# A change to a kernel

A Trainium2 kernel in raw Bass. Each change is traced through the code before it is run; then its result is given, and at the end why.

## The inputs

From the reference program:

~~~python
D_MODEL = 1024
BATCH = 1
SEQ = 256
DEPTH = 1
DEC_BATCH = 8
DEC_SEQ = 8
PAST_LEN = 1024
PAGE_SIZE = 128
D_HEAD = 64
MOBA_HEADS = 8
MOBA_BLOCK = 256
MOBA_TOPK = 3
NSA_HEADS = 8
NSA_KV_HEADS = 2
NSA_GROUP = NSA_HEADS // NSA_KV_HEADS
CMP_LEN = 32
CMP_STRIDE = 16
CMP_HIDDEN = 128
SLC_BLOCK = 64
SLC_TOPN = 16
WINDOW = 512
N_GROUPS = 4
EXPERTS_PER_GROUP = 8
N_EXPERTS = N_GROUPS * EXPERTS_PER_GROUP
D_EXPERT = 256
TOPK_IN_GROUP = 2
ROPE_THETA = 10000.0
EPS = 1e-6
Q_CHUNK = 128
TOKEN_BLOCK = 1024
NEG_INF = -1e30
BIG = 1e30
TINY = 1e-30
MOBA_WIDTH = MOBA_HEADS * D_HEAD
NSA_WIDTH = NSA_HEADS * D_HEAD
NSA_KV_WIDTH = NSA_KV_HEADS * D_HEAD
IN_SIZES = (MOBA_WIDTH,) * 3 + (NSA_WIDTH,) + (NSA_KV_WIDTH,) * 6 + (3 * NSA_HEADS, 2 * D_MODEL)
IN_COLS = sum(IN_SIZES)
kernel_name = 'hybrid_moba_nsa_hmoe_decode_step'
~~~

The reference program's inputs, by name, type and shape:

~~~text
x_prompt: float32 [1, 256, 1024]
x_sample: float32 [8, 8, 1024]
c_prompt: float32 [1, 1024]
c_sample: float32 [8, 1024]
cache_moba_k: float32 [1, 80, 128, 8, 64]
cache_moba_v: float32 [1, 80, 128, 8, 64]
cache_nsa_cmp_k: float32 [1, 80, 128, 2, 64]
cache_nsa_cmp_v: float32 [1, 80, 128, 2, 64]
cache_nsa_slc_k: float32 [1, 80, 128, 2, 64]
cache_nsa_slc_v: float32 [1, 80, 128, 2, 64]
state_nsa_win_k: float32 [1, 8, 512, 2, 64]
state_nsa_win_v: float32 [1, 8, 512, 2, 64]
page_table: int32 [8, 8]
w_ada: float32 [1, 1024, 6144]
b_ada: float32 [1, 6144]
norm_mix_g: float32 [1, 1024]
w_in: float32 [1, 1024, 4888]
pe_cmp_k: float32 [1, 32, 64]
w_cmp_k1: float32 [1, 2048, 128]
w_cmp_k2: float32 [1, 128, 64]
pe_cmp_v: float32 [1, 32, 64]
w_cmp_v1: float32 [1, 2048, 128]
w_cmp_v2: float32 [1, 128, 64]
w_br_a: float32 [1, 512, 1024]
w_br_b: float32 [1, 512, 1024]
w_out: float32 [1, 1024, 1024]
norm_ffn_g: float32 [1, 1024]
w_router_grp: float32 [1, 1024, 4]
w_router_exp: float32 [1, 1024, 32]
w_expert_in: float32 [1, 32, 1024, 512]
w_expert_out: float32 [1, 32, 256, 1024]
norm_final_g: float32 [1024]
~~~

## The kernel

This version passes the check below. Parts that the changes do not touch are left out, as marked.

~~~python
from contextlib import ExitStack
import concourse.bass as bass
from concourse import mybir
F32 = mybir.dt.float32
I32 = mybir.dt.int32
ALU = mybir.AluOpType
ACT = mybir.ActivationFunctionType
AX = mybir.AxisListType.X
P = 128
D = 1024
KD = D // P
NP_, NB, NQ = 256, 8, 8
NS = NB * NQ
N = NP_ + NS
# ... lines 15 to 22 left out
E = 32
EPS = 1e-6
# ... lines 25 to 44 left out
UNITS = 12
LAST = UNITS - 1
# ... lines 47 to 50 left out
BEHIND = {4: (0, 1), 5: (1, 1), 6: (3, 0), 7: (4, 1), 8: (6, 0), 9: (7, 1), 10: (9, 0), 11: (10, 1)}
NOWHERE = 1000000.0
WARM = 8
C_ID, C_ONE, C_HALF = 0, 128, 256
# ... lines 55 to 72 left out
V_B, V_G = 0, 48
# ... lines 74 to 79 left out
def build(nc, vec, x_t, pages, w_ada, w_in, w1, cmp_pages, k_pages, v_pages, win, w_br, w_out,
          w_ein, w_eout, consts, cond_of, win_state,
          o_y, o_kt, o_small, o_va, o_vs, o_zero, o_win, scratch, h_rows):
    with ExitStack() as ctx:
        def sem(name):
            return ctx.enter_context(nc.semaphore(name))
        TOTAL = 56200
        arena = ctx.enter_context(nc.sbuf_tensor("arena", [P, TOTAL], F32))
# ... lines 88 to 90 left out
        whole_i = ctx.enter_context(nc.sbuf_tensor("whole_tiles", [RT, E], I32))
        extra = ctx.enter_context(nc.sbuf_tensor("extra_tiles", [1, 1 + EXTRA], I32))
        page_row = ctx.enter_context(nc.sbuf_tensor("page_row", [1, NB * PAGES], I32))
        banks = [ctx.enter_context(nc.psum_tensor(f"bank{i}", [P, 512], F32)) for i in range(8)]
# ... lines 95 to 118 left out
        xT = keep(KD, N)
# ... lines 120 to 125 left out
        rstd = keep(N)
# ... lines 127 to 142 left out
        hT = xT
# ... lines 144 to 172 left out
        stP = [at(B + 3328 + 48 * k, 48) for k in range(4)]
        ptP = [at(B + 3520 + 1024 * k, 2, 384) for k in range(2)]
        ptC = [at(B + 4288 + 1024 * k, 256) for k in range(2)]
        pcn = vecs[:, V_W2K:V_W2K + 66]
        st = at(B + 3072, 64)
        pt = at(B, 6, 512)
        qz = [at(FREE, 2, 4, 32), at(B + 5568, 2, 4, 32)]
        qzb = [at(FREE + 256, 2, 64), at(B + 5824, 2, 64)]
        scales = at(B + 3136, 2, 4)
        osA, osB = at(B + 5952, 256), vcmp
        pen_e, pen_out = at(B + 3144, 16), at(B + 3160, 16)
        imp = at(B + 3176, 16)
        wbr_sb = at(A, 8, D)
        wo_sb = at(PJ, KD, D)
        assert PJ + 8192 <= A and A + 8192 <= A + 2 * UNIT
        scaled = mT[:, 8:16, :]
        cond_hot = cst[96:96 + NC, C_NEW:C_NEW + N]
        shift_rows = [cst[96:96 + NC, o:o + 512] for o in (C_TRI, C_COS)]
        cond_wide = cst[:, C_NEW:C_NEW + N]
        shift_wide = [cst[:, o:o + 512] for o in (C_TRI, C_COS)]
        shift_logits = cst[96:96 + NC, C_COS + 512:C_COS + 548]
        token_rstd = at(PJ + 1756, 4)
        sq2 = at(OT, KD, N)
        rt = PJ
        wtab, tokens = at(PJ + 2048, ALLU), at(FREE + 16 * ALLU, ALLU)
        hit, hitv = at(OT + 1024, 8, P), at(FREE, 8, 2 * ALLU)
        SPARE = PJ + 2048 + ALLU
        first_hit = at(SPARE, 8, P)
        ranked = at(SPARE + 1024, FREE_E, FREE_E)
        first_hitv = at(rt + 1870, 8, 3)
        hR = [at(o, D) for o in (MT, MT + 1024, OT, OT + 1024)]
        xeT = [at(MT + 2560 + D * k, KD, P) for k in range(2)]
        silS, actS = at(MT + 2048, 2, 256), at(MT + 4608, 2, 256)
        actT = at(OT + 2048, 2, 2, P)
        yeS = [at(o, D) for o in (OT + 1024, PJ, PJ + 1024, SPARE)]
# ... lines 208 to 213 stand in the diff
        wi2 = [at(M0 + o, 2, KD, 512) for o in (2 * PAIR + 4096, PAIR + 4096, 0)]
        sq3 = at(M0 + PAIR + 4096, KD, N)
        hits = [cst[:, o:o + N] for o in (C_TRI, C_COS)]
        LAST_BANKS = (0, 1, 3, 5, 2, 4, 6, 7)
        four_banks = [banks[k] for k in LAST_BANKS[0:4]]
        number = cst[:, C_SIN:C_SIN + N]
        def places_of(p):
            if p < 4 or p >= UNITS:
                return (0, 1) if p >= 3 else (2 * p, 2 * p + 1)
            return (5, 0, 1) if p % 2 else (2, 3, 4)
        def in_of(place):
            return wi2[place // 2][:, place % 2]
        def out_of(place):
            return wo2[place // 2][:, place % 2]
        def whole_loaded(p):
            return 16 + 48 * (p // 3) - (16 if p >= 3 and p % 3 == 0 else 0)
        ident = cst[:, C_ID:C_ID + 128]
        ones = cst[:, C_ONE:C_ONE + 128]
        cT = vecs[:, V_C:V_C + KD * NC].rearrange("p (k c) -> p k c", c=NC)
        gains = vecs[:, V_G:V_G + 3 * KD].rearrange("p (j k) -> p j k", k=KD)
        w2k, w2v = vecs[:, V_W2K:V_W2K + DH], vecs[:, V_W2V:V_W2V + DH]
        pe = vecs[:, V_PE:V_PE + 32].rearrange("p (v t) -> p v t", t=16)
        w_rt = vecs[:, V_WR:V_WR + KD * 36].rearrange("p (k n) -> p k n", n=36)
        idx = cst[:, C_IDX:C_IDX + 16]
        s_pg = sem("page_numbers_loaded_then_vectors_loaded_then_y_written")
        s_x, s_cst = sem("x_loaded"), sem("constants_loaded")
        s_w = [sem(f"weight_tile_loaded{k}") for k in range(3)]
        s_w1 = sem("cmp_value_weights_loaded")
        s_w1k, s_xc = sem("cmp_key_weights_loaded"), sem("cmp_pages_loaded_then_second_half_loaded")
        s_k = [sem(f"keys_loaded{g}") for g in range(2)]
        s_v = [sem(f"values_loaded{g}") for g in range(3)] + [sem("values_loaded3_then_second_half_of_out_weights")]
        s_wbr = [sem(f"branch_weights_loaded{h}") for h in range(2)]
        s_wo = [sem("out_weights_first_half_loaded"), s_v[3]]
        s_wi = [sem(f"expert_in_loaded{k}") for k in range(3)]
        s_wo2 = [sem(f"expert_out_loaded{k}") for k in range(3)]
# ... lines 249 to 262 left out
        s_cpx, s_cpt = sem("cmp_prompt_hid_out"), sem("cmp_prompt_hid_turned")
        s_cp, s_cpg, s_cp2, s_cpe = sem("cmp_prompt_hid"), sem("cmp_prompt_gelu"), sem("cmp_prompt_out"), sem("cmp_prompt_ready")
        s_cAB, s_cA = sem("cmp_products"), sem("cmp_odd_products_out")
        s_bd = sem("cond_padding_then_cmp_weight_sums_and_block_differences")
        s_cS, s_cg, s_c2, s_kcm = sem("cmp_hid_sum"), sem("cmp_gelu"), sem("cmp_out"), sem("cmp_ready")
        s_sc, s_max, s_exp = sem("p_scores"), sem("p_max"), sem("p_exp")
        s_fac, s_scD, s_scP = sem("p_factors"), sem("p_scaled_dve"), sem("p_scaled_pool")
        s_tr, s_ptA, s_ptD = sem("p_turned"), sem("p_probs_out_act"), sem("p_probs_out_dve")
        s_pv, s_oA, s_oD = sem("p_pv"), sem("p_out_moba"), sem("p_out_nsa")
        z_main, z_win = sem("s_page_scores"), sem("s_window_scores")
        z_qz, z_kd, z_small, z_sev = sem("q_blocks"), [sem(f"keys_used{g}") for g in range(2)], sem("s_scores"), sem("s_scores_out")
        z_cm, z_ce, z_pcn, z_imp = sem("cmp_max"), sem("cmp_exp"), sem("cmp_probs"), sem("cmp_group_sums")
        z_nm, z_ex, z_rr = sem("s_max"), sem("s_exp"), sem("s_scales")
        z_oA, z_oB, z_ot = sem("s_moba_rows_out"), sem("s_nsa_rows_out"), sem("s_out_turned")
        z_tr, z_tA, z_tD = sem("s_turned"), sem("s_turned_out_act"), sem("s_turned_out_dve")
        z_vd, z_oev = [sem(f"values_used{g}") for g in range(4)], sem("s_o_out")
        s_br, s_mg, s_op, s_x1 = sem("branch_proj"), sem("merged"), sem("out_proj"), sem("x1_chunk")
        s_sq2, s_ss2, s_u = sem("squares2"), sem("logits_and_square_sums"), sem("scaled_chunk")
        s_sh, s_she, s_rt = sem("shift_rows_turned"), sem("shift_rows_out"), sem("token_rstd_ready")
        s_lg, s_lc, s_le = sem("logits_turned"), sem("logit_diffs"), sem("logit_exps")
        s_tab, s_rows = sem("slot_tables"), sem("slot_tables_out")
        s_yt, s_hm = sem("out_rows_by_token"), sem("hits_of_unit_ready")
        s_m, s_pos = sem("chosen_and_hits"), sem("positions")
        s_hh = sem("first_rows_half_turned_then_first_hidden_half_then_second_rows_half_turned")
        s_ord = sem("experts_sorted_then_extra_tiles_ready")
        s_wh = [sem(f"expert_in_second_half_loaded{k}") for k in range(3)]
        s_ht, s_hr = sem("h_rows_turned"), sem("h_rows_ready")
        s_xt, s_xtA, s_xtD = sem("pair_rows_turned"), sem("pair_rows_out_act"), sem("pair_rows_out_dve")
        s_hd, s_sil, s_ac, s_at, s_atE = (sem("pair_hidden"), sem("pair_silu"), sem("pair_act"), sem("pair_act_turned"),
                                          sem("pair_act_out"))
        s_od, s_yA, s_yD = sem("pair_out"), sem("pair_out_act"), sem("pair_out_dve")
        s_xr = sem("x2_chunk_of_extra_pair")
        s_yx, s_xg = sem("extra_rows_by_token"), sem("extra_sample_rows_gated")
        s_x2, s_sq3, s_ss3, s_fin = (sem("x2_chunk"), sem("squares3"), sem("square_sums3"),
                                           sem("final_ready"))
        x_w = sem("extra_weights_loaded")
# ... lines 299 to 304 stand in the diff
                page_row[0:1, first:last], engines=(engine,), min_val=0, max_val=NPHYS - 1,
                skip_runtime_bounds_check_because="a page table holds numbers of pages of the cache")
            return numbers
        @block.sync
        def _(sp):
            sp.dma_start(page_row[:, :], pages).then_inc(s_pg, 16)
            sp.dma_start(w1_sb[0], w1[:, 0]).then_inc(s_w1k, 16)
            sp.dma_start(xT, x_t).then_inc(s_x, 16)
            sp.dma_start(cst[:, 0:C_FIRST], consts[:, 0:C_FIRST]).then_inc(s_cst, 16)
            sp.wait_ge(s_pg, 16)
            def page_of(b, p):
                return sp.value_load(page_row[0:1, b * PAGES + p:b * PAGES + p + 1], min_val=0, max_val=NPHYS - 1)
            def cmp_pages_of(half, first, last):
                for j in range(first, last):
                    pg = page_of(4 * half + j // PAGES, j % PAGES)
                    sp.dma_start(xc[:, j, :], cmp_pages[bass.ds(pg, 1), :, :].rearrange("o p n -> (o p) n"))\
                        .then_inc(s_xc, 16)
            def ring_used(kind, n):
                if kind == "a":
                    sp.wait_ge(s_ada, n + 1)
                elif n < T_TILES:
                    sp.wait_ge(s_proj, 4 * (n + 1))
                else:
                    sp.wait_ge(s_row, n - T_TILES + 5)
            def page_ids(i, b):
                return [page_of(2 * i + b, p) for p in range(PAGES)]
            def win_part(i, dst, w, s):
                for b in range(2):
                    sp.dma_start(dst[b][:, PAGES * 640:UNIT], win[w, 2 * i + b]).then_inc(s, 16)
            def part(i, g, pages_each, dst, src, w, s):
                if g == 0 and w == 1:
                    win_part(i, dst, w, s)
                for b in range(2):
                    for p in range(pages_each * g, pages_each * (g + 1)):
                        sp.dma_start(dst[b][:, p * 640:(p + 1) * 640],
                                     src[bass.ds(ids[i % 3][b][p], 1), :, :].rearrange("o p n -> (o p) n")).then_inc(s, 16)
# ... lines 341 to 365 left out
            def keys(i):
                for g in range(2):
                    if i:
                        sp.wait_ge(z_kd[g], i)
                    part(i, g, 4, kU, k_pages, 0, s_k[g])
# ... lines 371 to 374 left out
            def values(i):
                for g in range(4):
                    if i:
                        sp.wait_ge(z_vd[g], i)
                    part(i, g, 2, vU, v_pages, 1, s_v[g])
# ... lines 380 to 410 left out
            sp.dma_start(xT, x_t).then_inc(s_x, 16)
# ... lines 412 to 425 left out
            def half_in(p, of, part, which):
                s = s_wh[p % 3] if part else s_wi[p % 3]
                for u in which:
                    sp.dma_start(in_of(places_of(p)[u])[:, 4 * part:4 * part + 4].rearrange("p k n -> p (k n)"),
                                 w_ein[bass.ds(of[u], 1), :, 2048 * part:2048 * part + 2048].rearrange("o p n -> (o p) n"))\
                        .then_inc(s, 16)
            def unit_in(p, of, which):
                for part in range(2):
                    half_in(p, of, part, which)
# ... lines 435 to 462 left out
            for p in range(6, UNITS):
# ... lines 464 to 467 left out
                if p < LAST:
                    unit_out(p, of, (0, 1, 2))
                else:
                    for half, s in enumerate((s_wo2[LAST % 3], s_lw)):
# ... lines 472 to 490 left out
            for k in range(0, KD, 2):
                sp.wait_ge(s_fin, k + 2)
                sp.dma_start(o_y[:, k:k + 2, :], xT[:, k:k + 2, :]).then_inc(s_pg, 16)
# ... lines 494 to 497 left out
        def _(te):
# ... lines 499 to 526 left out
            def cmp_first(half, v, first, last):
                te.wait_ge(s_bd, 9 + 2 * v if half else 4 + 3 * v)
                for t in range(first, last):
# ... lines 530 to 533 left out
                if last == 8:
# ... lines 535 to 563 left out
            for f in range(WARM):
                if f == WARM // 2:
                    te.wait_ge(s_cst, 16)
                    te.wait_ge(s_sq, 1)
                    for k in range(KD):
                        m = mm(banks[5][:, 0:N], ones, sq[:, k, :], start=(k == 0), stop=(k == KD - 1))
# ... lines 570 to 621 left out
            for v in range(2):
                for g in range(2):
                    for t2 in range(2):
                        m = mm(banks[4][DH * t2:DH * (t2 + 1), P * (2 * v + g):P * (2 * v + g + 1)],
                               ident[:, DH * g:DH * (g + 1)], kvc[:, 3 * v, t2:NP_:2], start=True, stop=True)
# ... lines 627 to 640 left out
            mm(banks[4][:, 0:64], hp[0:64, :], ident[0:64, 0:64], start=True, stop=True).then_inc(s_cpt, 1)
# ... lines 642 to 664 left out
            def late_chunk(c, first, last):
# ... lines 666 to 669 left out
                elif first == 0:
                    te.wait_ge(s_pev, c)
                for k in range(first, last):
                    m = mm(banks[7][:, 0:N], ring[q][:, k, P * (c - LATE):P * (c - LATE + 1)], hT[:, k, :],
                           start=(k == 0), stop=(k == KD - 1))
                if last == KD:
# ... lines 676 to 692 left out
            def p_turn(n):
# ... lines 694 to 698 left out
                for u in range(2):
                    for j in range(3):
                        m = te.transpose(banks[4 + u][:, P * j:P * (j + 1)], sP[n % 4][:, u, P * j:P * (j + 1)], ident)
                if n % 3 == 2:
                    for c in range(2):
                        m = te.transpose(banks[4 + c][0:64, 384:512], sCm[(n // 3) % 2][:, c, :], ident)
# ... lines 705 to 818 left out
            def smp_turn(i):
                for j, n in enumerate((2, 2, 2, 3, 3, 3) if i else (1, 1, 2, 3, 3, 3)):
# ... lines 821 to 829 left out
                    for c in range(4):
                        if j < 5:
                            src = (sM_old, sM_old, sW, sS_old, sS_old)[j][:, (0, 512, 0, 0, 512)[j] + P * c:][:, 0:P]
                            m = te.transpose(bank[:, P * c:P * (c + 1)], src, ident)
                        else:
                            src = (sM_new, sS_new, sW[:, 512:576], pcn[:, 1:65])[c]
                            m = te.transpose(bank[0:64, P * c:P * (c + 1)], src, ident)
# ... lines 837 to 874 left out
            def smp_out_turn(i):
# ... lines 876 to 879 left out
                heads = ident.rearrange("p (f x n) -> p f x n", x=2, n=16)
# ... lines 881 to 883 left out
                te.transpose(banks[7][:, 128:256], osB, ident).then_inc(z_ot, 1)
# ... lines 885 to 902 left out
            for k in range(KD):
                mm(banks[7 - k // 4][96:96 + NC, P * (k % 4):P * (k % 4 + 1)], mod[:, 24 + k, :], ident, start=True, stop=True)
# ... lines 905 to 933 left out
            for k in range(KD):
# ... lines 935 to 937 left out
                m = mm(banks[0][64:P, 0:N], ones[:, 0:64], sq2[:, k, :], start=(k == 0), stop=(k == KD - 1))
            m.then_inc(s_ss2, 1)
            def turn_scaled(n):
                for c in range(4):
                    mm(banks[2 + n % 4][0:RT, P * c:P * (c + 1)], scaled[:, 4 * (n // 4) + c, RT * (n % 4):RT * (n % 4 + 1)], ident,
# ... lines 943 to 948 left out
            te.wait_ge(s_rms, 2)
            for t in range(4):
                m = te.transpose(banks[1][0:RT, 72 * t:72 * t + 65], rstd[0:65, RT * t:RT * (t + 1)], ident[0:65, 0:65])
# ... lines 952 to 955 left out
            def h_rows_of(first, last):
                for n in range(first, last):
# ... lines 958 to 964 left out
            for g in range(1, 5):
                mm(banks[1][0:RT, E * g:5 * E], ones[0:RT, 0:RT], chosen[:, 0:E * (5 - g)], start=(g == 1), stop=(g == 4))
# ... lines 967 to 970 left out
            def first_rows(t, half):
                for k in range(4):
                    m = mm(banks[half][:, P * k:P * (k + 1)], hR[t][0:RT, P * (4 * half + k):P * (4 * half + k + 1)], first_slots[0:RT, t, :],
                           start=(t == 0 and k == 0), stop=(t == 3 and k == 3))
                return m
            for t in range(4):
                te.wait_ge(s_m, 2 + t)
                te.wait_ge(s_hr, 1 + t)
                m = first_rows(t, 0)
            m.then_inc(s_hh, 1)
            te.wait_ge(s_m, 6)
            te.wait_ge(s_hr, 8)
            for j in range(8):
                m = mm(banks[3][:, 0:3], first_hit[0:RT, j, :], first_hitv[0:RT, j, :], start=(j == 0), stop=(j == 7))
            m.then_inc(s_tab, 1)
            def all_tables():
                te.wait_ge(s_m, 7)
                for j in range(8):
                    m = mm(banks[6][:, 0:2 * ALLU], hit[0:RT, j, :], hitv[0:RT, j, :], start=(j == 0), stop=(j == 7))
                m.then_inc(s_tab, 1)
            def turn_rows(p, halves=(0, 1)):
                if 0 in halves:
                    te.wait_ge(s_xl[p % 3], 16 * (p // 3 + (p % 3 > 0)))
                    te.wait_ge(s_xtA, p)
                if 1 in halves:
                    te.wait_ge(s_xtD, p)
                if p - 1 in BEHIND:
                    q, half = BEHIND[p - 1]
                    te.wait_ge(s_x2, 8 * q + 4 * half + 2)
                for k in (4 * h + c for h in halves for c in range(4)):
                    m = te.transpose(banks[k // 4][:, P * (k % 4):P * (k % 4 + 1)], xeS[p % 3][:, P * k:P * (k + 1)], ident)
                if 1 in halves:
                    m.then_inc(s_xt, 1)
                else:
                    m.then_inc(s_hh, 1)
            def tiles_of(p):
                turn = CAP * (p % 2)
                if 3 <= p < UNITS:
# ... lines 1009 to 1018 stand in the diff
            def hidden(p):
                te.wait_ge(s_xtA, p + 1)
                if p >= 4:
                    te.wait_ge(s_xtD, p + 1)
                if p in BEFORE:
                    by_token(*BEFORE[p])
                te.wait_ge(s_wi[p % 3], whole_loaded(p))
                if p >= 2:
                    te.wait_ge(s_ac, p)
                for k in range(KD):
                    if k == 4:
                        if p < 4:
                            te.wait_ge(s_xtD, p + 1)
                        if p in AMID:
                            by_token(*AMID[p])
                        if p >= 3:
                            te.wait_ge(s_wh[p % 3], whole_loaded(p) - 16)
                    for r, n, e in tiles_of(p):
# ... lines 1037 to 1043 stand in the diff
                    for r, n, e in tiles_of(0):
                        m = mm(banks[2][r:r + n, :], xeT[0][:, k, r:r + n], wi2[0][:, e, k, :], start=(k == 0), stop=(k == KD - 1))
                return m
            def turn_act(p):
                te.wait_ge(s_ac, p + 1)
                if p >= 2:
                    te.wait_ge(s_atE, p - 1)
                for j in range(2):
                    c = 256 * (p % 2) + P * j
                    m = te.transpose(banks[4][:, c:c + P], actS[:, p % 2, P * j:P * (j + 1)], ident)
                m.then_inc(s_at, 1)
            def unit_output(p, half):
                if half == 0:
                    te.wait_ge(s_wo2[p % 3], whole_loaded(p))
                    te.wait_ge(s_atE, p + 1)
                elif p == LAST:
                    te.wait_ge(s_lw, 48)
                if p:
                    te.wait_ge(s_yA if half == 0 else s_yD, p)
                for j in range(2):
                    for r, n, e in tiles_of(p):
                        m = mm(banks[6 + half][r:r + n, :], actT[:, p % 2, j, r:r + n], out_of(places_of(p)[e])[:, half, j, :],
                               start=(j == 0), stop=(j == 1))
                m.then_inc(s_od, 1)
            te.wait_ge(s_wi[0], 16)
            te.wait_ge(s_xtA, 1)
            first_hidden(0).then_inc(s_hh, 1)
            for t in range(4):
                m = first_rows(t, 1)
            m.then_inc(s_xt, 1)
            turn_rows(1, (0,))
            te.wait_ge(s_xtD, 1)
            first_hidden(1).then_inc(s_hd, 1)
            turn_rows(1, (1,))
            for p in range(1, 4):
                hidden(p)
                if p == 1:
                    turn_act(0)
                    all_tables()
                turn_rows(p + 1)
                if p == 1:
                    te.wait_ge(s_rows, 3)
                for half in range(2):
                    unit_output(p - 1, half)
                turn_act(p)
            for half in range(2):
                unit_output(3, half)
            for p in range(4, LAST):
                hidden(p)
                turn_act(p)
                turn_rows(p + 1)
                for half in range(2):
                    unit_output(p, half)
# ... lines 1097 to 1103 stand in the diff
                    te.wait_ge(s_hm, UNITS)
                for c in range(4 * half, 4 * half + 4):
                    te.wait_ge(s_x2, min(8 * LAST, 8 * LAST + c - 3))
# ... lines 1107 to 1116 stand in the diff
                turn_rows(p)
                te.wait_ge(x_w, 64 * (x + 1))
                te.wait_ge(s_xtA, p + 1)
                te.wait_ge(s_xtD, p + 1)
                te.wait_ge(s_ac, p)
                for k in range(KD):
                    for r, n, e in tiles_of(p):
                        m = mm(banks[2][r:r + n, :], xeT[p % 2][:, k, r:r + n], in_of(e)[:, k, :],
                               start=(k == 0), stop=(k == KD - 1))
                m.then_inc(s_hd, 1)
                turn_act(p)
                te.wait_ge(s_atE, p + 1)
                for half in range(2):
                    te.wait_ge(s_yA if half == 0 else s_yD, p)
                    for j in range(2):
                        for r, n, e in tiles_of(p):
                            m = mm(banks[6 + half][r:r + n, :], actT[:, p % 2, j, r:r + n], out_of(e)[:, half, j, :],
                                   start=(j == 0), stop=(j == 1))
                    m.then_inc(s_od, 1)
                te.wait_ge(s_hm, UNITS + x + 1)
                te.wait_ge(s_yA, p + 1)
                te.wait_ge(s_yD, p + 1)
                for c in range(KD):
                    if 8 * x + c:
                        te.wait_ge(s_xr, 8 * x + c)
                    mm(banks[5][:, 0:N], yeS[0][:, P * c:P * (c + 1)], hits[0], start=True, stop=True).then_inc(s_yx, 1)
                te.wait_ge(s_xr, 8 * (x + 1))
                if x + 1 < EXTRA // 2:
                    with te.If(n_extra > 2 * (x + 1)):
# ... lines 1146 to 1157 stand in the diff
                last_by_token(1)
                square_sums()
        @block.scalar
        def _(sc):
# ... lines 1162 to 1168 stand in the diff
                sc.wait_ge(s_cAB, 4 * half + 2 * v + 1)
                if n:
                    sc.wait_ge(s_cS, n)
                act(hO, banks[2 * v][:, 0:256].rearrange("p (x n) -> p x n", n=32), ACT.Copy).then_inc(s_cA, 1)
            def cmp_gelu(half, v):
                n = 2 * half + v
                sc.wait_ge(s_cS, n + 1)
                sc.wait_ge(s_pbv, 2)
                if half:
                    sc.wait_ge(s_c2, v + 1)
                act(gl[:, v].rearrange("p g b n -> p (g b n)"), hS.rearrange("p a n -> p (a n)"),
                    ACT.Gelu_apprx_tanh, bias=peb[:, v:v + 1]).then_inc(s_cg, 1)
            sc.wait_ge(s_pg, 16)
            first_pages = page_numbers(mybir.EngineType.Activation, 16, 32)
            for j, pg in enumerate(first_pages):
                sc.dma_start(xc[:, 16 + j, :], cmp_pages[bass.ds(pg, 1), :, :].rearrange("o p n -> (o p) n"))\
                    .then_inc(s_xc, 16)
            rms(1)
            sc.wait_ge(s_pg, 32)
            sc.wait_ge(s_bd, 1)
            act(condS[:, :, 0:NC], cT, ACT.Silu).then_inc(s_silu, 1)
            cmp_odd_out(0, 0)
            cmp_odd_out(0, 1)
            cmp_gelu(0, 0)
            sc.wait_ge(s_h, 1)
            for k in range(1, KD, 2):
                act(hT[:, k, 0:NP_], sq[:, k, 0:NP_], ACT.Identity, bias=mod[:, k, 0:1], scale=scl[:, 0, k, 0:1]).then_inc(s_silu, 1)
            cmp_gelu(0, 1)
            for c in range(ROT + 1):
                sc.wait_ge(s_proj, c + 1)
                if c == ROT:
                    act(kvc[:, 3, :], banks[c % 4][:, 0:N], ACT.Copy).then_inc(s_pev, 1)
                    break
                if c >= 3:
                    sc.wait_ge(s_rope, c - 2)
# ... lines 1204 to 1337 left out
            for k in range(KD):
                sc.wait_ge(s_x1, k + 1)
                act(sq2[:, k], xT[:, k], ACT.Square).then_inc(s_sq2, 1)
            rms(2)
            sc.wait_ge(s_lc, 1)
            g4 = at(rt + 160, 4, 4)
            act(at(rt + 368, 4, 4)[0:RT], g4[0:RT], ACT.Exp).then_inc(s_le, 1)
            def h_row_out(n):
                sc.wait_ge(s_ht, n + 1)
                act(hR[n % 4][0:RT, 512 * (n // 4):512 * (n // 4 + 1)], banks[2 + n % 4][0:RT, :], ACT.Copy,
                    scale=token_rstd[0:RT, n % 4:n % 4 + 1]).then_inc(s_hr, 1)
            for n in range(5):
                h_row_out(n)
            sc.wait_ge(s_lc, 2)
            act(at(rt + 384, 4)[0:RT], at(rt + 208, 4)[0:RT], ACT.Exp).then_inc(s_le, 1)
            for n in range(5, 8):
                h_row_out(n)
            def pair_silu(p):
                sc.wait_ge(s_hd, p + 1)
                if p >= 2:
                    sc.wait_ge(s_ac, p - 1)
                act(silS[:, p % 2, :], banks[3 if p == 1 else 2][:, 0:256], ACT.Silu).then_inc(s_sil, 1)
            def rows_out(p):
                if p < 2:
                    sc.wait_ge(s_hh, 2 * p + 1)
                else:
                    sc.wait_ge(s_xt, p + 1)
                if p >= 2:
                    sc.wait_ge(s_hd, p - 1)
                act(xeT[p % 2][:, 0:4, :], banks[0][:, :].rearrange("p (k n) -> p k n", n=P), ACT.Copy).then_inc(s_xtA, 1)
                if p == 1:
                    pair_silu(0)
                if p < 2:
                    sc.wait_ge(s_xt, p + 1)
                    act(xeT[p % 2][:, 4:8, :], banks[1][:, :].rearrange("p (k n) -> p k n", n=P), ACT.Copy).then_inc(s_xtD, 1)
            def pair_out(p):
                sc.wait_ge(s_od, p * 2 + 1)
                if 4 <= p < UNITS:
                    sc.wait_ge(s_yt, 8 * (p - 3))
# ... lines 1377 to 1382 stand in the diff
            act(warm, ones[0:1, 0:1], ACT.Silu)
            rows_out(0)
            for p in range(4):
                if p:
                    pair_silu(p)
                rows_out(p + 1)
                if p == 1:
                    sc.wait_ge(s_rows, 3)
                if p == 2:
                    sc.wait_ge(s_ord, 2)
                if p:
                    pair_out(p - 1)
            pair_out(3)
            for p in range(4, LAST):
                pair_silu(p)
                rows_out(p + 1)
                pair_out(p)
            pair_silu(LAST)
            pair_out(LAST)
            n_extra = sc.value_load(extra[0:1, 0:1], min_val=0, max_val=EXTRA)
            def extra_pair(x):
                p = UNITS + x
                with sc.If(n_extra > 2 * x):
                    rows_out(p)
                    pair_silu(p)
                    if x:
                        sc.wait_ge(s_yx, 8 * x)
                    pair_out(p)
                    if x + 1 < EXTRA // 2:
                        extra_pair(x + 1)
            extra_pair(0)
            for k in range(KD):
                sc.wait_ge(s_x2, 8 * LAST + k + 1)
                act(sq3[:, k], xT[:, k], ACT.Square).then_inc(s_sq3, 1)
            rms(3)
        @block.vector
        def _(ve):
# ... lines 1420 to 1433 left out
            def root(total, n):
                ve.tensor_scalar(rstd, total, 1.0 / D, EPS, ALU.mult, ALU.add).then_inc(s_ms, 1)
                ve.wait_ge(s_rms, n)
                link(ve.reciprocal(rstd, rstd))
            def normed(dst):
                return ve.tensor_tensor(dst, xT, rstd.unsqueeze(1).to_broadcast([P, KD, N]), ALU.mult)
# ... lines 1440 to 1464 left out
            def scales_of(j):
                m = ve.scalar_tensor_tensor(scl[:, j], mod[:, 8 + 24 * j:16 + 24 * j, :], 1.0,
                                       gains[:, j].unsqueeze(2).to_broadcast([P, KD, NC]), ALU.add, ALU.mult)
# ... lines 1468 to 1472 left out
            def cmp_sums(half, v):
# ... lines 1474 to 1478 left out
                first, second = banks[2 * v + 1][:, 256:512], banks[2 * v + 1][:, 0:256]
                ve.tensor_tensor(hS[:, :, 0:63:2], hO, first.rearrange("p (x n) -> p x n", n=32), ALU.add)
# ... lines 1481 to 1492 left out
            ve.tensor_tensor(sq, xT, xT, ALU.mult).then_inc(s_sq, 1)
            ve.wait_ge(s_ss, 1)
            root(banks[5][:, 0:N], 1)
# ... lines 1496 to 1589 left out
            def p_scale(n):
# ... lines 1591 to 1601 left out
                fac = ve.reciprocal(st[:, 32:32 + w], st[:, 24:24 + w])
# ... lines 1603 to 1649 left out
            def smp_cmp_end(i):
                ve.wait_ge(z_ce, i + 1)
                link(ve.tensor_scalar(st[:, 34:35], st[:, 34:35], TINY, None, ALU.max))
                link(ve.reciprocal(st[:, 35:36], st[:, 34:35]))
# ... lines 1654 to 1692 left out
            def smp_scales(i):
# ... lines 1694 to 1697 left out
                link(ve.reciprocal(scales[:, i % 2, 0:3], st[:, 44:47]))
# ... lines 1699 to 1763 left out
            def residual(c, bank, g0, s, before=0, gated=None):
                if before + c:
                    ve.wait_ge(s, before + c)
                ve.scalar_tensor_tensor(xT[:, c, 0:NP_], bank[:, 0:NP_], mod[:, g0 + c, 0:1], xT[:, c, 0:NP_], ALU.mult, ALU.add)
# ... lines 1768 to 1774 left out
                ve.tensor_tensor(xT[:, c, NP_:N], xT[:, c, NP_:N], tmp, ALU.add).then_inc(s, 1)
            for c in range(KD):
# ... lines 1777 to 1779 left out
                ve.tensor_scalar(scaled[:, c, 0:NP_], xT[:, c, 0:NP_], scl[:, 1, c, 0:1], None, ALU.mult)
                ve.tensor_tensor(scaled[:, c, NP_:N].rearrange("p (b q) -> p b q", q=NQ),
                                 xT[:, c, NP_:N].rearrange("p (b q) -> p b q", q=NQ),
# ... lines 1783 to 1786 left out
            ve.tensor_copy(rstd[0:36, :], banks[0][0:36, 0:N])
            ve.tensor_scalar(rstd[64:P, :], banks[0][64:P, 0:N], 1.0 / D, EPS, ALU.mult, ALU.add).then_inc(s_ms, 1)
            ve.wait_ge(s_rms, 2)
            ve.tensor_tensor(cond_hot, cond_hot, rstd[96:96 + NC, :], ALU.mult)
            ve.wait_ge(s_lg, 1)
            turned = banks[1][:, 0:288].rearrange("p (t n) -> p t n", n=72)
            ve.reciprocal(token_rstd[0:RT], turned[0:RT, :, 64]).then_inc(s_rt, 1)
# ... lines 1794 to 1829 left out
            first, second, chosen = at(rt + 600, 4, E), at(rt + 730, 4, E), at(rt + 900, 4, E)
            for ch, o in ((first, oh1), (second, oh2)):
# ... lines 1832 to 1834 left out
            ve.tensor_tensor(chosen[R], first[R], second[R], ALU.add).then_inc(s_m, 1)
# ... lines 1836 to 1840 left out
            ve.reciprocal(gw[R], gw[R])
            link(ve.reciprocal(tot[R], tot[R]))
# ... lines 1843 to 1865 left out
            lowi, highi, turni, quarter = (whole_i[:, 8 * k:8 * k + 8] for k in range(4))
            def slot_of():
                ve.tensor_scalar(turni, index[:, :], 1, CAP, ALU.logical_shift_right, ALU.bitwise_and)
                ve.tensor_scalar(quarter, index[:, :], 3, 32, ALU.logical_shift_right, ALU.bitwise_and)
                link(ve.tensor_scalar(lowi, index[:, :], P - 1, None, ALU.bitwise_and))
                link(ve.tensor_tensor(lowi, lowi, turni, ALU.bitwise_xor))
                link(ve.tensor_tensor(lowi, lowi, quarter, ALU.bitwise_xor))
# ... lines 1873 to 1893 left out
            for t in range(4):
                m = ve.tensor_scalar(first_slots[R, t], slots_here, rowE[R, t:t + 1], None, ALU.is_equal)
            link(m)
            for t in range(4):
                ve.scalar_tensor_tensor(first_slots[R, t], slots_here, rowE[R, 4 + t:5 + t], first_slots[R, t], ALU.is_equal, ALU.add)\
# ... lines 1899 to 1956 left out
            for r, ch in enumerate((first, second)):
# ... lines 1958 to 1981 left out
            which, tab = big[0:1].rearrange("p a b c -> p (a b c)"), at(rt + 1500, 16)
            for k in range(EXTRA):
                link(ve.tensor_scalar(which[:, 0:E], ends[1][0:1, 16:48], k + 0.5, None, ALU.is_le))
                link(ve.tensor_reduce(tab[0:1, 1 + k:2 + k], which[:, 0:E], AX, ALU.add))
            link(ve.tensor_scalar(tab[0:1, 1:1 + EXTRA], tab[0:1, 1:1 + EXTRA], E - 1.0, None, ALU.min))
            link(ve.tensor_copy(tab[0:1, 0:1], ends[1][0:1, 47:48]))
            ve.tensor_copy(extra[:, :], tab[0:1, 0:1 + EXTRA]).then_inc(s_ord, 1)
            for k, (t0, tn) in enumerate(TOK):
                m = ve.tensor_scalar(number[:, t0:t0 + tn], cst[:, C_ROW:C_ROW + tn], float(P) * k, None, ALU.add)
            link(m)
            def hits_of(p, n):
                ve.tensor_scalar(hits[n], number, tokens[:, p:p + 1], None, ALU.is_equal).then_inc(s_hm, 1)
            def by_token(p, half, first=0, last=4):
                for c in range(4 * half + first, 4 * half + last):
                    ve.wait_ge(s_yt, 8 * p + c + 1)
                    residual(c, four_banks[c % 4], 40, s_x2, 8 * p)
                if half and last == 4 and p + 2 < UNITS:
                    hits_of(p + 2, p % 2)
            for p in range(2, 4):
                rows_out(p + 1)
                pair_act(p)
                pair_out(p - 1)
                act_out(p)
            for q in range(2):
                hits_of(q, q)
            pair_out(3)
            for p in range(4, UNITS):
                by_token(*BEFORE[p])
                if p in AMID:
                    by_token(*AMID[p])
                pair_act(p)
                if p < LAST:
                    by_token(*BEHIND[p], 0, 2)
                    act_out(p)
                    by_token(*BEHIND[p], 2, 4)
# ... lines 2017 to 2024 stand in the diff
                p = UNITS + x
                hits_of(p, 0)
                rows_out(p)
                pair_act(p)
                act_out(p)
                pair_out(p)
                for c in range(KD):
                    ve.wait_ge(s_yx, 8 * x + c + 1)
                    residual(c, banks[5], 40, s_xr, 8 * x, s_xg)
                ve.wait_ge(s_xr, 8 * (x + 1))
                if x + 1 < EXTRA // 2:
                    with ve.If(n_extra > 2 * (x + 1)):
                        extra_pair(x + 1)
            def tail():
                for c in range(KD):
# ... lines 2040 to 2049 stand in the diff
            with ve.Else():
                chain[0] = links
                extra_pair(0)
                tail()
        @block.gpsimd
        def _(po):
            zeros = vA.rearrange("p t n -> p (t n)")[:, 0:D]
            po.wait_ge(s_pg, 16)
            po.memset(zeros, 0.0).then_inc(s_z, 1)
            po.wait_ge(s_h, 5)
            po.dma_start(o_win[0], win_state[0]).then_inc(s_out, 16)
            po.dma_start(o_win[1], win_state[1]).then_inc(s_out, 16)
            po.wait_ge(s_z, 1)
            po.dma_start(o_zero, zeros[:, 0:256]).then_inc(s_zf, 16)
            po.wait_ge(s_rope, ROT)
            po.dma_start(o_kt, kA).then_inc(s_out, 16)
            po.wait_ge(s_pev, ROT + 1)
            po.dma_start(o_small, kvc).then_inc(s_out, 16)
            po.wait_ge(s_rowV, 3)
            po.dma_start(o_va[:, 0:2, :], vA[:, 0:2, :]).then_inc(s_out, 16)
            po.dma_start(o_va[0:64, 2, :], vA[0:64, 2, :]).then_inc(s_out, 16)
            po.wait_ge(s_rowA, 6)
            po.dma_start(o_vs[:, 0:2, :], vS[:, 0:2, :]).then_inc(s_out, 16)
            po.dma_start(o_vs[0:64, 2, :], vS[0:64, 2, :]).then_inc(s_out, 16)
            po.dma_start(scratch, gate[0:NS, 2, :]).then_inc(s_gs, 16)
            po.wait_ge(s_gs, 16)
            by_head = scratch.rearrange("(i b q) (h j) -> b h q i j", b=2, q=NQ, j=3)
            for b in range(2):
                for h in range(H):
                    row = 64 * b + 8 * h
                    po.dma_start(gateS[row:row + 8, :, :], by_head[b, h]).then_inc(s_gs, 16)
            def smp_zeros(k):
                po.memset(qz[k], 0.0).then_inc(s_z, 1)
                po.wait_ge(s_z, k + 2)
            def smp_queries(i):
                if i >= 2:
# ... lines 2086 to 2185 left out
def kernel(**inputs):
# ... lines 2187 to 2194 left out
    xt = np.concatenate([a["x_prompt"].reshape(-1, D), a["x_sample"].reshape(-1, D)]).T
# ... lines 2196 to 2204 left out
    q_b = w[:, 1536:2048].reshape(D, 2, 4, DH).transpose(0, 2, 1, 3).reshape(D, 512)
    gates = w[:, 2816:2840].reshape(D, H, 3)[:, :, [1, 2, 0]].reshape(D, GATES)
    turned = np.concatenate([w[:, 0:1024], q_b, w[:, 2048:2176], w[:, 2304:2432], w[:, 2560:2688],
                             w[:, 2176:2304], w[:, 2840:4888]], axis=1)
    rows = np.concatenate([w[:, 1024:1536], w[:, 2432:2560], w[:, 2688:2816], gates,
                           np.zeros((D, 232), w.dtype)], axis=1)
# ... lines 2211 to 2217 left out
    ins = {
# ... lines 2219 to 2228 left out
        "w_br": kp(np.concatenate([a["w_br_a"][0],
                                   a["w_br_b"][0].reshape(2, 4, DH, D).transpose(1, 0, 2, 3).reshape(512, D)])),
# ... lines 2231 to 2248 left out
    args.append(nc.dram_tensor("h_rows", (N, D), F32, kind="Internal").ap())
    build(nc, *args)
    got = _run(nc, [arrays], core_ids=[0]).results[0]
    y = got["out_y"].transpose(2, 1, 0).reshape(N, D)
# ... lines 2253 to 2267 left out
    return (c_(y[:NP_].reshape(1, NP_, D)), c_(y[NP_:].reshape(NB, NQ, D)),
            p_(kt), p_(va), p_(kc), p_(vc), p_(ks), p_(vs), pw(kw), pw(vw),
            s_(kt), s_(va), s_(kc), s_(vc), s_(ks), s_(vs), sw(0, kw), sw(1, vw))
~~~

## The check

Each version is built for the chip and then run in the instruction-level simulator with its race detector on. The run must end, and the outputs must be finite and agree with the reference within bounds. A version can fail by a data race, a semaphore race, a deadlock, NaN or inf, wrong values, a read of memory that it has not written, or a refusal by the build. The simulator fills memory that was never written with NaN and refuses most reads of bytes that still belong to an earlier tile.

## Change 1, to the kernel above

~~~diff
--- before.py
+++ after.py
@@ -208,6 +208,8 @@
         PAIR = 12288
         M0 = TOTAL - 3 * PAIR
         first_slots = at(SPARE + 1024 + FREE_E * FREE_E, 4, P)
+        pick = first_slots
+        narrow = rstd[:, 0:N // 4]
         xeS = [at(o, D) for o in (MT, SPARE + 1024 + FREE_E * FREE_E + 4 * P, OT)]
         assert SPARE + 2048 + FREE_E * FREE_E + 4 * P <= M0
         wo2 = [at(M0 + o, 2, 2, 2, 512) for o in (2 * PAIR, PAIR, 8192)]
@@ -299,6 +301,7 @@
         s_ch = sem("vector_chain")
         s_z = sem("gpsimd_zeros_written")
         s_ms, s_rms = sem("mean_square"), sem("root_mean_square")
+        s_pick, s_inv, s_all = sem("row_pickers_ready"), sem("last_factors_ready"), sem("last_factors_on_all_rows")
         block = ctx.enter_context(nc.Block())
         def page_numbers(engine, first, last):
             _, numbers = nc.values_load_multi_w_load_instructions(
@@ -1009,10 +1012,10 @@
                     turn ^= 32 * (p // 2 % 2)
                     return [(r ^ turn, 32, max(0, r // 32 - (2 if p == 3 else 1))) for r in range(0, P, 32)]
                 return [(turn, CAP, 0), (CAP - turn, CAP, 1)]
-            def by_token(p, half):
+            def by_token(p, half, first=0, last=4):
                 te.wait_ge(s_hm, p + 1)
                 te.wait_ge(s_yD if half else s_yA, p + 1)
-                for c in range(4 * half, 4 * half + 4):
+                for c in range(4 * half + first, 4 * half + last):
                     if 8 * p + c >= 4:
                         te.wait_ge(s_x2, 8 * p + c - 3)
                     mm(four_banks[c % 4][:, 0:N], yeS[p % 4][:, P * c:P * (c + 1)], hits[p % 2], start=True, stop=True).then_inc(s_yt, 1)
@@ -1037,7 +1040,7 @@
                         m = mm(banks[3 if p == 1 else 2][r:r + n, :], xeT[p % 2][:, k, r:r + n], in_of(places_of(p)[e])[:, k, :],
                                start=(k == 0), stop=(k == KD - 1))
                 m.then_inc(s_hd, 1)
-                if p in BEHIND:
+                if p in BEHIND and p < LAST:
                     by_token(*BEHIND[p])
             def first_hidden(half):
                 for k in range(4 * half, 4 * half + 4):
@@ -1097,7 +1100,9 @@
             te.wait_ge(s_ord, 2)
             n_extra = te.value_load(extra[0:1, 0:1], min_val=0, max_val=EXTRA)
             hidden(LAST)
+            by_token(*BEHIND[LAST], 0, 2)
             turn_act(LAST)
+            by_token(*BEHIND[LAST], 2, 3)
             def last_by_token(half):
                 te.wait_ge(s_yD if half else s_yA, UNITS)
                 if half == 0:
@@ -1107,10 +1112,20 @@
                     mm(banks[LAST_BANKS[c]][:, 0:N], yeS[LAST % 4][:, P * c:P * (c + 1)], hits[LAST % 2],
                        start=True, stop=True).then_inc(s_yt, 1)
             def square_sums():
+                quarter = N // 4
                 for k in range(KD):
                     te.wait_ge(s_sq3, k + 1)
-                    m = mm(banks[0][:, 0:N], ones, sq3[:, k, :], start=(k == 0), stop=(k == KD - 1))
+                    for g in range(4):
+                        m = mm(banks[0][32 * g:32 * (g + 1), 0:quarter], ones[:, 0:32], sq3[:, k, quarter * g:quarter * (g + 1)],
+                               start=(k == 0), stop=(k == KD - 1))
                 m.then_inc(s_ss3, 1)
+                for k in range(2):
+                    mm(banks[3][:, 0:N], ones, sq3[:, k, :], start=True, stop=True)
+                te.wait_ge(s_pick, 1)
+                te.wait_ge(s_inv, 1)
+                for g in range(4):
+                    m = mm(banks[1][:, quarter * g:quarter * (g + 1)], pick[:, g, :], narrow, start=True, stop=True)
+                m.then_inc(s_all, 1)
             def extra_pair(x):
                 p = UNITS + x
                 te.wait_ge(s_x2, 8 * LAST)
@@ -1146,12 +1161,14 @@
                         extra_pair(x + 1)
             with te.If(n_extra < 1):
                 unit_output(LAST, 0)
+                by_token(*BEHIND[LAST], 3, 4)
                 last_by_token(0)
                 unit_output(LAST, 1)
                 last_by_token(1)
                 square_sums()
             with te.Else():
                 unit_output(LAST, 0)
+                by_token(*BEHIND[LAST], 3, 4)
                 unit_output(LAST, 1)
                 extra_pair(0)
                 last_by_token(0)
@@ -1162,7 +1179,7 @@
             act = sc.activation
             def rms(n):
                 sc.wait_ge(s_ms, n)
-                part = rstd[64:P, :] if n == 2 else rstd
+                part = (rstd, rstd[64:P, :], narrow)[n - 1]
                 act(part, part, ACT.Sqrt).then_inc(s_rms, 1)
             def cmp_odd_out(half, v):
                 n = 2 * half + v
@@ -1377,6 +1394,7 @@
                 y = yeS[p % 4 if p < UNITS else 0]
                 act(y[:, 0:512], banks[6][:, :], ACT.Copy, scale=wtab[:, p:p + 1]).then_inc(s_yA, 1)
                 if p == LAST:
+                    act(warm, ones[0:1, 0:1], ACT.Sqrt)
                     sc.wait_ge(s_od, p * 2 + 2)
                     act(y[:, 512:1024], banks[7][:, :], ACT.Copy, scale=wtab[:, p:p + 1]).then_inc(s_yD, 1)
             warm = at(rt + 2040, 1)[0:1]
@@ -2017,8 +2035,9 @@
                     rows_out(p + 1)
                     pair_out(p)
                 else:
+                    by_token(*BEHIND[p], 0, 1)
                     act_out(p)
-                    by_token(*BEHIND[p])
+                    by_token(*BEHIND[p], 1, 4)
             ve.wait_ge(s_ord, 2)
             n_extra = ve.value_load(extra[0:1, 0:1], min_val=0, max_val=EXTRA)
             def extra_pair(x):
@@ -2040,10 +2059,16 @@
                     ve.wait_ge(s_yt, 8 * LAST + c + 1)
                     residual(c, banks[LAST_BANKS[c]], 40, s_x2, 8 * LAST)
                 ve.wait_ge(s_ss3, 1)
-                root(banks[0][:, 0:N], 3)
+                ve.tensor_scalar(narrow, banks[0][:, 0:N // 4], 1.0 / D, EPS, ALU.mult, ALU.add).then_inc(s_ms, 1)
+                ve.wait_ge(s_rms, 3)
+                ve.reciprocal(narrow, narrow).then_inc(s_inv, 1)
+                ve.wait_ge(s_all, 1)
                 for k in range(KD):
-                    ve.scalar_tensor_tensor(xT[:, k, :], xT[:, k, :], gains[:, 2, k:k + 1], rstd, ALU.mult, ALU.mult)\
+                    ve.scalar_tensor_tensor(xT[:, k, :], banks[1][:, 0:N], gains[:, 2, k:k + 1], xT[:, k, :], ALU.mult, ALU.mult)\
                         .then_inc(s_fin, 1)
+            for g in range(4):
+                m = ve.tensor_scalar(pick[:, g, :], ones, ident[:, 32 * g:32 * g + 1], None, ALU.mult)
+            m.then_inc(s_pick, 1)
             links = chain[0]
             with ve.If(n_extra < 1):
                 tail()
~~~

### Trace

1. The diff in order.
 - Names `pick` (alias of `first_slots`, [P,4,128]) and `narrow` (`rstd[:, 0:80]`, as N = 320).
 - Semaphores `s_pick`, `s_inv`, `s_all`.
 - TensorE `by_token` gains `first, last`; `hidden(LAST)` no longer calls it for `BEHIND[LAST]`. Chunks 4 and 5 of unit 10 come before `turn_act(LAST)`, chunk 6 after it, chunk 7 after `unit_output(LAST, 0)`.
 - `square_sums`: four 32-row column tiles in bank 0, two unused products in bank 3, four spreading products in bank 1.
 - ScalarE: `rms(3)` works on `narrow`; a `Sqrt` into `warm` is added inside `pair_out(LAST)`.
 - VectorE: residuals of unit 10 are split around `act_out(LAST)`; the tail uses `narrow` and bank 1; `pick` is filled.

2. Split sums. Does bank 0 hold what is wanted? For g = 0..3 the output is rows 32g..32g+31, columns 0..79, with `ones[:, 0:32]` and `sq3[:, k, 80g:80g+80]`. Every row of quadrant g ends with the sums of tokens 80g..80g+79. The four accumulation groups are open together in one bank, but the Trainium skill's PSUM page makes the bits clear per bank × quadrant, so `start` at g = 1 leaves quadrant 0 alone. All 128 rows are written, so `narrow` is full on reading.

3. Spreading. `pick[:, g, :] = ones * ident[:, 32g]` is 1 on row 32g and 0 elsewhere. Its product with `narrow` gives every row the value `narrow[32g, n]`, placed at columns 80g of bank 1. Columns 0, 80, 160, 240 with width 80 fill 320. The four starts clear bits of the bank, but none of these products accumulates, so the data stays. The values are right.

4. Order of the new tail. VectorE increments `s_ms` to 3, ScalarE takes the root and raises `s_rms` to 3, VectorE inverts and raises `s_inv`, TensorE waits 1 and raises `s_all`, VectorE waits 1. No cycle. The in-place `reciprocal` reads data that `s_rms` covers. The final `scalar_tensor_tensor` has one PSUM input, bank 1, and one SBUF tensor, which is legal. Its xT was last written by residuals reaching `s_x2` = 96, covered through `s_sq3` 8 and `s_ss3`. Dropping `link` leaves no VectorE read of its own fresh output.

5. Could bank 0, 1 or 3 still be read by a residual? `s_sq3` = k+1 follows `s_x2` = 88+k+1. Bank 0 belongs to chunk 0, so k = 0 already covers it. Banks 1 and 3 are touched after `s_sq3` = 8, when every residual is done. This is closed by `te.wait_ge(s_sq3, k + 1)`.

6. Does filling `pick` disturb `first_slots`? Its reads are the `first_rows` products, finished before `s_xt` = 1, long before VectorE leaves the unit loop. The next buffer, `xeS[1]`, starts 512 words later, exactly the size of `pick`; `yeS[3]` ends at SPARE + 1024, below it. `s_pick` rises once on the last of four in-order writes. Clean.

7. Progress around unit 11. TensorE chunks c = 4, 5, 6 of unit 10 wait for `s_x2` 81, 82, 83. VectorE reaches 84 with chunks 0..3 of unit 10, provided BEFORE/AMID place (10, 0) ahead; those tables are left out. VectorE takes residual 4 (`s_yt` 85) before `act_out`, and TensorE issues that chunk before `turn_act(LAST)`. Chunk 7 waits 84 and is issued after `unit_output(LAST, 0)`, whose needs (`s_wo2[2]` 160, `s_yA` 11, `s_atE` 12) do not depend on chunk 7. VectorE's residual 7 comes after `act_out`. No deadlock appears.

8. The added `act(warm, ones[0:1, 0:1], ACT.Sqrt)`. Where does `warm` lie? `warm = at(rt + 2040, 1)[0:1]` with `rt = PJ`: partition 0, word PJ + 2040. The row buffers are `yeS = [OT + 1024, PJ, PJ + 1024, SPARE]`, each 1024 words. `yeS[2]` covers PJ+1024..PJ+2047, so `warm` is its column 1016 on partition 0. The original `Silu` use ran before `rows_out(0)`, when that buffer was not yet holding unit output.

9. Who reads `yeS[2]` near the new write? Unit 10 has 10 % 4 = 2, and `BEHIND[11]` is (10, 1). Chunk 7 reads `yeS[2][:, 896:1024]`, which includes column 1016. Chunks 4, 5 and 6 stop at column 895.

10. Is chunk 7's read ordered against the `warm` write? On ScalarE: `sc.wait_ge(s_od, 23)`, then `sc.wait_ge(s_yt, 8 * (11 - 3))` = 64, the bank 6 copy raising `s_yA` to 12, then the `Sqrt` write. `s_od` = 23 comes from `unit_output(LAST, 0)`. On TensorE chunk 7 stands after that product, so 23 says nothing about it; 64 in `s_yt` is far short of chunk 7's 88. In the other direction, chunk 7 waits for `s_hm` 11, `s_yD` 11 and `s_x2` 84, none raised after the `Sqrt`. The next ScalarE wait, `s_od` 24, comes after the write. Both branches place chunk 7 the same way.

11. Effect. The read and the write share four bytes with nothing between them. Before the change `hidden(LAST)` issued chunk 7 ahead of `unit_output(LAST, 0)`, and `s_od` 23 would have covered it, since matmuls complete in order. Moving chunk 7 behind the output product opened the gap. If the write landed first, row 0 of that unit would carry 1.0 in column 1016, a wrong value; the overlap itself does not depend on timing.

12. Weighing. The tail arithmetic, banks and semaphore counts hold. The unordered pair of step 10 exists on every schedule and in both branches, so the race detector should name it before any value comparison. The forecast is a data race on `yeS[2]` column 1016, partition 0, between ScalarE's warming `Sqrt` and TensorE's chunk 7 of unit 10.

Verdict before the run: it fails with a data race (chance of passing: 4 in 100).

### Result

The version failed with a data race.

~~~text
RaceCondition: Single-core race (core 0)
WRITE(arena) without proper synchronization with prior op READ(arena) which is PE instruction #2564, but this WRITE is only synchronized with PE instructions through #2563.
Prior Instruction I-5867 :  PE Matmult wait:S[x2_chunk]>=84 out=[dt.float32@bank5_set:[[512, 128], [1, 320]]] in=[dt.float32@arena_set+258:[[56200, 128], [1, 320]], dt.float32@arena_set+15950:[[56200, 128], [1, 128]]] start_tensor_calc=True stop_tensor_calc=True tile_size=(128, 128) tile_position=(0, 0)  update:S[out_rows_by_token]++1
Current Instruction I-7061 : ACT Activation out=[dt.float32@arena_set+16070:[[56200, 1], [1, 1]]] in=[dt.float32@arena_set+128:[[56200, 1], [1, 1]], 0, 1, 0] func=ActivationFunctionType.Sqrt 
~~~

## Trying a fix

Step 10 already names this pair. The message's READ starts at 15950 and spans 128 words; the `Sqrt` WRITE at 16070 is word 120, column 1016. PE #2564 is chunk 7 and waits for `x2_chunk` 84; coverage stops at #2563. The repair needs a ScalarE wait past chunk 7: `s_od` 24.

~~~diff
--- before.py
+++ after.py
@@ -1395,7 +1395,7 @@
                 act(y[:, 0:512], banks[6][:, :], ACT.Copy, scale=wtab[:, p:p + 1]).then_inc(s_yA, 1)
                 if p == LAST:
-                    act(warm, ones[0:1, 0:1], ACT.Sqrt)
                     sc.wait_ge(s_od, p * 2 + 2)
                     act(y[:, 512:1024], banks[7][:, :], ACT.Copy, scale=wtab[:, p:p + 1]).then_inc(s_yD, 1)
+                    act(warm, ones[0:1, 0:1], ACT.Sqrt)
             warm = at(rt + 2040, 1)[0:1]
             act(warm, ones[0:1, 0:1], ACT.Silu)
~~~

In both branches chunk 7 precedes `unit_output(LAST, 1)` on TensorE, so `s_od` 24 covers its read before the moved `Sqrt` writes. The bank 7 copy fills `yeS[3]`, which does not contain `warm`, and no later printed line reads `yeS[2]`. Semaphore counts and memory use stay unchanged, and the warming remains before `rms(3)`. The remaining risk is a fault in the new tail that this race hid; its printed waits and banks appear sound. Chance of passing: 90 in 100.

The patched version passed the check.

The run confirms that the race is gone and that this version meets the check; the patched version was not run on a chip. The patch cures the fault: `warm` keeps its word, and the wait for `s_od` 24 covers chunk 7 in both branches. It gives up the early `Sqrt`, which can no longer be issued before that wait or ahead of the bank 7 copy. The try says that the repair needs a ScalarE wait past chunk 7, which is too strict: placing `warm` in a word that no live buffer holds would also remove the overlap.

## Why change 1 failed

The deciding rule, from the message, is that a write needs a wait covering another engine's earlier read of the same bytes. Before the change these lines were safe because ScalarE wrote nothing to `warm` in `pair_out(LAST)`. A chip has the same gap: the Trainium skill's overview page calls unsynchronised access to one memory a real hazard. A write landing first would put 1.0 into the operand. That damage is possible, not run.

The trace in hindsight. Steps 8 to 10 decided it, and they hold: they placed the word in a live buffer, found its reader and showed that no ScalarE wait covered it. Step 7 leaned on the left-out BEFORE and AMID tables for its progress argument. The patched version keeps the split of unit 10, the quadrant sums, the spreading products and the new semaphores, and its pass settles that doubt in the simulator, for the branch on `n_extra` that the run took. No second fault was named.

To carry over. When a change adds a write to a scratch word, or moves a read of the buffer that contains it, work out which live buffer that is, then check that the waits ahead of the write cover every read of the old data on other engines.
